# A change to a kernel

A Trainium2 kernel in raw Bass. Each change is traced through the code before it is run; then its result is given, and at the end why.

## The inputs

From the reference program:

~~~python
D_MODEL = 1024
BATCH = 1
SEQ = 512
DEPTH = 2
GRID_W = 64
CTX_LEN = 256
NORM_EPS = 1e-6
HEAD_DIM = D_MODEL // 16
GLA_HEADS = 4
GLA_DV = HEAD_DIM
GLA_DK = HEAD_DIM // 2
GLA_GATE_RANK = 16
GLA_TAU = 16.0
GLA_CHUNK = 64
NAT_HEADS = 4
NAT_DH = HEAD_DIM
NAT_WIN_R = 8
NAT_WIN_C = 16
DIFF_HEADS = 4
DIFF_DH = HEAD_DIM
Q_BLOCK = 128
ROPE_BASE = 10000.0
PEER_HEADS = 8
PEER_NKEYS = 128
PEER_EXPERTS = PEER_NKEYS * PEER_NKEYS
PEER_QDIM = 128
PEER_HALF = PEER_QDIM // 2
PEER_TOPK = 16
PEER_TOKEN_BLOCK = 128
GLA_WIDTH = GLA_HEADS * GLA_DV
NAT_WIDTH = NAT_HEADS * NAT_DH
DIFF_WIDTH = DIFF_HEADS * 2 * DIFF_DH
MIX_WIDTH = GLA_WIDTH + NAT_WIDTH + DIFF_WIDTH
PROJ_SIZES = (GLA_HEADS * GLA_DK, GLA_HEADS * GLA_DK, GLA_WIDTH, GLA_WIDTH, GLA_GATE_RANK, GLA_GATE_RANK,
              NAT_WIDTH, NAT_WIDTH, NAT_WIDTH, DIFF_WIDTH, DIFF_WIDTH, DIFF_WIDTH)
PROJ_WIDTH = sum(PROJ_SIZES)
kernel_name = "hybrid_gla_natten_diffattn_peer_dit"
def setup_inputs(seed: int = 0) -> dict:
    key = jax.random.key(seed)
    ks = jax.random.split(key, 21)
    D = D_MODEL
    def nrm(k, shape, s):
        return jax.random.normal(k, shape, jnp.float32) * s
    return {
        "x": nrm(ks[0], (BATCH, SEQ, D), 1.0),
        "c": nrm(ks[1], (BATCH, D), 1.0),
        "ctx": nrm(ks[2], (BATCH, CTX_LEN, D), 1.0),
        "c_ctx": nrm(ks[3], (D,), 1.0),
        "ada_w": nrm(ks[4], (DEPTH, D, 6 * D), 0.5 * D ** -0.5),
        "ada_b": nrm(ks[5], (DEPTH, 6 * D), 0.01),
        "norm1_g": 1.0 + nrm(ks[6], (DEPTH, D), 0.02),
        "norm2_g": 1.0 + nrm(ks[7], (DEPTH, D), 0.02),
        "w_in": nrm(ks[8], (DEPTH, D, PROJ_WIDTH), D ** -0.5),
        "gla_gate_up": nrm(ks[9], (DEPTH, 2, GLA_GATE_RANK, GLA_HEADS * GLA_DK), GLA_GATE_RANK ** -0.5),
        "gla_gate_b": 1.0 + nrm(ks[10], (DEPTH, 2, GLA_HEADS * GLA_DK), 0.1),
        "gla_norm_g": 1.0 + nrm(ks[11], (DEPTH, GLA_WIDTH), 0.02),
        "nat_rpb": nrm(ks[12], (DEPTH, NAT_HEADS, 2 * NAT_WIN_R - 1, 2 * NAT_WIN_C - 1), 0.1),
        "diff_lambda": nrm(ks[13], (DEPTH, 4, DIFF_DH), 0.1),
        "diff_norm_g": 1.0 + nrm(ks[14], (DEPTH, DIFF_WIDTH), 0.02),
        "w_out": nrm(ks[15], (DEPTH, MIX_WIDTH, D), MIX_WIDTH ** -0.5),
        "peer_wq": nrm(ks[16], (DEPTH, D, PEER_HEADS * PEER_QDIM), D ** -0.5),
        "peer_subkeys": nrm(ks[17], (DEPTH, 2, PEER_NKEYS, PEER_HALF), PEER_HALF ** -0.5),
        "peer_u": nrm(ks[18], (DEPTH, PEER_EXPERTS, D), D ** -0.5),
        "peer_v": nrm(ks[19], (DEPTH, PEER_EXPERTS, D), PEER_HEADS ** -0.5),
        "final_g": 1.0 + nrm(ks[20], (D,), 0.02),
    }
def setup_inputs(seed=0):
    import zlib
    import numpy as np
    out = dict(_drawn_inputs(seed))
    spreads = {}
    factors = {'ada_b': 3.184,
     'norm1_g': 5.821,
     'norm2_g': 15.387,
     'gla_gate_b': 5.074,
     'gla_norm_g': 8.0,
     'nat_rpb': 8.0,
     'diff_lambda': 5.866,
     'diff_norm_g': 37.867,
     'final_g': 8.747}
    for name, (base, spread) in spreads.items():
        noise = np.random.default_rng([zlib.crc32(name.encode()), seed]).standard_normal(out[name].shape)
        drawn = base * np.exp(spread * noise) if base else spread * noise
        out[name] = jnp.asarray(drawn.astype(out[name].dtype))
    for name, factor in factors.items():
        out[name] = (out[name] * factor).astype(out[name].dtype)
    return out
~~~

## The kernel

This version passes the check below. Parts that the changes do not touch are left out, as marked.

~~~python
from contextlib import ExitStack
from math import exp as _exp
import numpy as np
import concourse.bass as bass
from concourse import mybir
ALU = mybir.AluOpType
ACT = mybir.ActivationFunctionType
F32 = mybir.dt.float32
U8 = mybir.dt.uint8
U32 = mybir.dt.uint32
AX_X = mybir.AxisListType.X
P = 128
D = 1024
KD = D // P
DEPTH = 2
# ... lines 16 to 37 left out
RING = 8
# ... lines 39 to 69 left out
    def sem(self, name):
        s = self.stack.enter_context(self.nc.semaphore(f"{self.name}_{name}"))
        self.sems.append(s)
        return s
# ... lines 74 to 107 left out
        self.eng, self.sem, self.count = eng, sem, 0
# ... lines 109 to 122 left out
def ada_strips(nc, m, acc, w, k):
    for strip in range(4):
        mm = nc.tensor.matmul(acc[32 * strip:32 * strip + 2], m.silu[:, :, k], w[:, 512 * strip:512 * strip + 512],
# ... lines 126 to 135 left out
def setup(nc, m, PR, HT, first_w, scratch):
    with Stage(nc, "setup") as st:
# ... lines 138 to 145 left out
        acc = st.ps("acc", [P, 512])
# ... lines 147 to 153 left out
        with nc.Block() as block:
# ... lines 155 to 168 left out
            def _(act):
# ... lines 170 to 186 left out
                for stream in range(2):
                    act.wait_ge(spreads, stream + 1)
                    nc.scalar.activation(sh[:, stream].rearrange("p (a n) -> p a n", a=2), spread[:, 0:2], ACT.Copy).then_inc(shifts, 1)
                act.wait_ge(squared, NT)
            @block.tensor
            def _(pe):
# ... lines 193 to 196 left out
                for k in range(KD):
                    pe.wait_ge(ada[k], 16)
                    ada_strips(nc, m, acc, w[:, k], k).then_inc(used, 1)
# ... lines 200 to 210 left out
            def _(dve):
# ... lines 212 to 221 left out
                for strip in range(4):
                    row = rows[32 * strip:32 * strip + 2]
                    nc.vector.tensor_tensor(row, row, acc[32 * strip:32 * strip + 2], ALU.add).then_inc(added, 1)
# ... lines 225 to 231 left out
def norm_modulate(nc, m, l, gain, which, t0, t1, HT, st, block, ht, rows_of, H=None, after=None, ready=False):
    sc, sh, g, junk = rows_of[:, 0:2], rows_of[:, 2:4], rows_of[:, 4], rows_of[:, 5]
    stat = st.sb("stat", [P, 4, NT])
    own = H is None
    h = st.sb("h", [P, 2, D]) if own else H
    tr = st.ps("htr", [P, 2, 2, 512])
    rows, ssq, mean, root, inv = (st.sem(x) for x in ("mod_rows", "ssq", "mean", "root", "inv"))
    coef, hs, hb, trs, shifts = (st.sem(x) for x in ("coef", "hscaled", "h", "htr", "shifts"))
    ev0, ev1 = ht
    tiles = list(range(t0, t1))
# ... lines 242 to 253 left out
    def _(act):
# ... lines 255 to 260 left out
        for i, t in enumerate(tiles):
            act.wait_ge(trs, i + 1)
            nc.scalar.activation(HT[:, 0:4, t * P:(t + 1) * P], tr[:, i % 2, 0].rearrange("p (k n) -> p k n", n=P),
                                 ACT.Copy).then_inc(ev0, 1)
    @block.vector
    def _(dve):
# ... lines 267 to 280 left out
        def evacuate(i):
            t = tiles[i]
            dve.wait_ge(trs, i + 1)
            nc.vector.tensor_copy(HT[:, 4:8, t * P:(t + 1) * P],
                                  tr[:, i % 2, 1].rearrange("p (k n) -> p k n", n=P)).then_inc(ev1, 1)
        for i, t in enumerate(tiles):
            if own and i >= 2:
                dve.wait_ge(trs, i - 1)
            nc.vector.scalar_tensor_tensor(out=h[:, i % 2 if own else t], in0=m.X[:, t], scalar=stat[:, 3, t:t + 1],
                                           in1=sc[:, 0 if t < CT else 1], op0=ALU.mult, op1=ALU.mult).then_inc(hs, 1)
# ... lines 291 to 294 left out
    def _(pool):
        if not ready:
            pool.wait_ge(shifts, 16 * len(streams))
        for i, t in enumerate(tiles):
            pool.wait_ge(hs, i + 1)
# ... lines 300 to 302 left out
    def _(pe):
        for i, t in enumerate(tiles):
            pe.wait_ge(hb, i + 1)
            if i >= 2:
                pe.wait_ge(ev0, i - 1)
                pe.wait_ge(ev1, i - 1)
# ... lines 309 to 314 left out
def project(nc, m, l, HT, PR, w, scratch):
    last = l == DEPTH - 1
    first = l == 0
    WR, BANKS, AR = PROJ_RING, 3, 2
# ... lines 319 to 322 left out
    with Stage(nc, f"proj{l}") as st:
        acc = st.ps("acc", [P, BANKS, 512])
# ... lines 325 to 337 left out
        with nc.Block() as block:
            def product(pe, i):
# ... lines 340 to 351 left out
                for k in range(KD):
                    mm = nc.tensor.matmul(acc[:, i % BANKS, 0:wd], HT[:, k, t * P:(t + 1) * P], w[:, c % WR, k, 0:wd],
# ... lines 354 to 423 left out
            def _(dve):
                for i, (c, t) in enumerate(work):
                    c0, wd, _ = chunks[c]
                    dve.wait_ge(prods, i + 1)
                    nc.vector.tensor_copy(PR[:, t, c0:c0 + wd], acc[:, i % BANKS, 0:wd]).then_inc(ev, 1)
# ... lines 429 to 441 left out
def build(nc, a, out, stop=None, keep=None):
# ... lines 443 to 450 left out
    with ExitStack() as ctx:
# ... lines 452 to 466 left out
        m.ug = [ctx.enter_context(nc.semaphore(f"u_rows{i}")) for i in range(RING)]
        m.vg = [ctx.enter_context(nc.semaphore(f"v_rows{i}")) for i in range(RING)]
# ... lines 469 to 513 left out
def gla_gates(nc, m, l, PR, QT, KT, B, QW, S, orders):
    with Stage(nc, f"gates{l}") as st:
# ... lines 516 to 520 left out
        U = st.sb("U", [P, 2, 256])
        tr = st.ps("tr", [P, 2, 512])
        Z = st.ps("Z", [P, 2, 1024])
        acc = st.ps("acc", [P, 2, 512])
# ... lines 525 to 530 left out
        with nc.Block() as block:
# ... lines 532 to 536 left out
            def _(pe):
                pe.wait_ge(small, 32)
                nc.tensor.transpose(acc[:, 0, 0:2], brow[:], m.small[0:2, 0:2]).then_inc(btr, 1)
# ... lines 540 to 562 left out
                for i, (d, n) in enumerate(steps):
# ... lines 564 to 569 left out
                    nc.tensor.matmul(acc[:, i % 2, 0:256], KN[:, d, t], PR[:, t, GV:GV + 256],
                                     start=True, stop=True).then_inc(upd, 1)
            @block.scalar
            def _(act):
                for t in range(NT):
                    act.wait_ge(trs, t + 1)
                    act.wait_ge(evg, t + 1)
                    nc.scalar.activation(KT[:, t * P:(t + 1) * P], tr[:, t % 2, P:2 * P], ACT.Copy).then_inc(evk, 1)
# ... lines 578 to 593 left out
                for i, (d, n) in enumerate(steps):
                    act.wait_ge(ktr, i + 1)
                    nc.scalar.activation(KN[:, d, orders[d][n]], tr[:, i % 2, 0:P], ACT.Copy).then_inc(kn, 1)
            @block.vector
            def _(dve):
# ... lines 599 to 603 left out
                nc.vector.tensor_copy(bcol[:], acc[:, 0, 0:2]).then_inc(bready, 1)
# ... lines 605 to 632 left out
                for i, (d, n) in enumerate(steps):
                    t = orders[d][n]
                    dve.wait_ge(upd, i + 1)
                    nc.vector.tensor_tensor(U[:, d], acc[:, i % 2, 0:256], m.block, ALU.mult).then_inc(us, 1)
                    dve.wait_ge(us, i + 1)
                    link(nc.vector.scalar_tensor_tensor(out=S[:, d, n + 1], in0=S[:, d, n], scalar=tot[:, d, t:t + 1],
                                                        in1=U[:, d], op0=ALU.mult, op1=ALU.add))
def level_half(ap, s, half):
    return ap.rearrange("p (n a s) -> p n a s", a=2, s=s)[:, :, half]
def gla_scores(nc, m, l, t0, PR, Y, QT, KT, B, QW, S, orders):
    tiles = [(d, t) for d in range(2) for t in range(t0, NT)]
    n_dir = NT - t0
    BANKS = 6
    OPERANDS_AT, EVACUATE_AT = 1, 3
    with Stage(nc, f"glascore{l}") as st:
# ... lines 648 to 656 left out
        masked, zeroed, subs, absd, decays, khat, qf, qexp, scs, cps, outs, ev0, ev1, chain = (st.sem(x) for x in (
            "masks", "zeroed", "subs", "absd", "decays", "khat", "qf", "qexp", "scores", "copies", "outs", "ev0", "ev1", "chain"))
        head_rows = [slice(32 * h, 32 * h + 32) for h in range(HEADS)]
        with nc.Block() as block:
# ... lines 661 to 667 left out
            def _(act):
# ... lines 669 to 674 left out
                def expand(n):
# ... lines 676 to 680 left out
                    for h, rows in enumerate(head_rows):
                        nc.scalar.activation(Q[rows, n % 2, NLEV - 1, h], QT[rows, t * P:(t + 1) * P], ACT.Copy)
                    act.wait_ge(qf, n + 1)
                    for h, rows in enumerate(head_rows):
                        ins = nc.scalar.activation(Q[rows, n % 2, 0:NLEV - 1, h], QF[rows], ACT.Copy)
# ... lines 686 to 689 left out
                for n in range(len(tiles)):
# ... lines 691 to 694 left out
                    if 0 < n <= n_dir:
                        act.wait_ge(outs, n)
                        nc.scalar.activation(Y[:, tiles[n - 1][1], 0:256], O[:, (n - 1) % 2, 0:256], ACT.Copy).then_inc(ev0, 1)
# ... lines 698 to 707 left out
            def _(pe):
                def output(n):
                    d, t = tiles[n]
                    pe.wait_ge(cps, NLEV * (n + 1))
                    if n >= 2:
                        pe.wait_ge(*((ev0, n - 1) if n - 2 < n_dir else (ev1, n - 1 - n_dir)))
# ... lines 714 to 736 left out
            def _(dve):
# ... lines 738 to 754 left out
                def evacuate(n):
                    d, t = tiles[n]
                    if d == 1:
                        dve.wait_ge(outs, n + 1)
                        if n == n_dir:
                            dve.wait_ge(ev0, n_dir)
                        nc.vector.tensor_tensor(Y[:, t, 0:256], Y[:, t, 0:256], O[:, n % 2, 0:256], ALU.add).then_inc(ev1, 1)
# ... lines 762 to 802 left out
def attention(nc, m, l, PR, Y, kind):
# ... lines 804 to 816 left out
    with Stage(nc, f"{kind}{l}") as st:
# ... lines 818 to 847 left out
        with nc.Block() as block:
# ... lines 849 to 934 left out
            def _(act):
                for t in range(NT):
# ... lines 937 to 940 left out
                    for half in range(2):
                        rows = slice(64 * half, 64 * half + 64)
                        ins = nc.scalar.activation(QT[rows, :, half, t * P:(t + 1) * P],
                                                   S[rows, t % 2, 0:CQ * P].rearrange("p (c n) -> p c n", n=P),
                                                   ACT.Copy, scale=64 ** -0.5)
# ... lines 946 to 966 left out
                def final(u):
# ... lines 968 to 970 left out
                    nc.scalar.activation(Y[:, t, y0 + h * dv:y0 + (h + 1) * dv], O[:, u % 2, 0:dv], ACT.Copy, scale=factor)
# ... lines 972 to 976 left out
                for u in range(N):
# ... lines 978 to 983 left out
                    nc.scalar.activation(AT[:, u % 2, 0:n], tr[:, 0, 0:n], ACT.Copy).then_inc(eva, 1)
# ... lines 985 to 1163 left out
            at = link.mark(nc.vector.tensor_tensor(s.hot[:], stretch(s.partf[:, half, heads].rearrange("p (n o) -> p n o", o=1), TOPK),
                                                   bcast(s.iota, 1, HH * TOPK), ALU.is_equal))
            yield
            link.hold(at)
            hot = s.hot[:].rearrange("p (h k) j -> p h k j", h=HH)
            at = link.mark(nc.vector.tensor_tensor(hot, hot, bcast(s.idxf[:, half, a:a + HH], 2, TOPK), ALU.mult))
            yield
            link.hold(at)
            at = link.mark(nc.vector.tensor_reduce(s.sel[:, half, heads], s.hot[:], AX_X, ALU.add))
            yield
        link.hold(at)
        at = link.mark(nc.vector.scalar_tensor_tensor(out=s.sel[:, 2, heads], in0=s.sel[:, 0, heads], scalar=float(NKEYS),
                                                      in1=s.sel[:, 1, heads], op0=ALU.mult, op1=ALU.add))
        yield
        link.hold(at)
        at = link.mark(nc.vector.tensor_scalar(s.chosen[:, place, heads], s.sel[:, 2, heads], float(l * EXPERTS), None, ALU.add))
        yield
        link.hold(at)
        nc.vector.tensor_copy(s.expert[:, place, heads], s.chosen[:, place, heads]).then_inc(sems.chosen, 1)
    dve.wait_ge(sems.soft, j + 1)
    soft = s.soft[:].rearrange("p (h k) -> p h k", k=TOPK)
    at = link.mark(nc.vector.tensor_reduce(s.sums[:, 0], soft, AX_X, ALU.add))
    yield
    link.hold(at)
    at = link.mark(nc.vector.reciprocal(s.sums[:, 1], s.sums[:, 0]))
    yield
    link.hold(at)
    nc.vector.tensor_tensor(s.gate[:, place].rearrange("p (h k) -> p h k", k=TOPK), soft,
                            stretch(s.sums[:, 1].rearrange("p (h o) -> p h o", o=1), TOPK), ALU.mult).then_inc(sems.gated, 1)
def retrieve(nc, dve, link, s, sems, ps, l, j, place):
    for h in range(PH):
        yield from search(nc, dve, link, s, sems, ps, PH * j + h)
    yield from select(nc, dve, link, s, sems, l, j, place)
def softmax_exp(nc, act, s, sems, j):
    act.wait_ge(sems.shifted, j + 1)
    nc.scalar.activation(s.soft[:], s.soft[:], ACT.Exp).then_inc(sems.soft, 1)
def search_sems(st):
    sems = Model()
    sems.queries, sems.keyed, sems.searched, sems.shifted, sems.soft, sems.chosen, sems.gated, sems.chain = (
        st.sem(x) for x in ("queries", "keyed", "searched", "shifted", "soft", "chosen", "gated", "chain"))
    return sems
def experts(nc, m, l, t0, Y, out):
    tiles = list(range(NT - HIDDEN, NT)) + list(range(CT, NT - HIDDEN)) + list(range(t0, CT))
    T = len(tiles)
    n_heads = T * HEADS
    rstat = m.rstat
    GROUPS, GROUP = 32, 4
    RGROUPS = RING // GROUP
    u_rows, v_rows = (m.a[n].rearrange("l e d -> (l e) d") for n in ("peer_u", "peer_v"))
    more = l + 1 < DEPTH
    CW = 256
    CHUNKS = 6 * D // CW
    MOD_AT, MOD_ADD = [4, 10, 16, 22], [56, 104]
# ... lines 1217 to 1223 stand in the diff
    LENT = ALONE // (2 * RING)
    SIDE_STEP, HELD = 6, 6
    SCORES_AT = {0: 0, 20: 1}
    U_ALL, V_ALL = T * SLOTS, T * SLOTS
    TAIL = V_ALL - SLOTS - LAG
    streams = [0, 1] if t0 < CT else [0]
    norm_streams = [0, 1] if t0 < CT else [1]
    with Stage(nc, f"experts{l}") as st:
        s = Model()
        s.U, s.V = st.sb("U", [P, RING, D]), st.sb("V", [P, RING, D])
        w_out, wq = s.U, s.V
        s.H = Y
        s.QT = st.sb("QT", [P, NT, PH, P])
        rows = s.QT[:, 1:NT].rearrange("p t h n -> p t (h n)")
        n_s = len(norm_streams)
        g, sc, sh = rows[:, 0], rows[:, 1:1 + n_s], rows[:, 1 + n_s:1 + 2 * n_s]
        lent = st.sb("lent", [P, KD * TOK])
        HT = lent[:].rearrange("p (k n) -> p k n", n=TOK)
        s.spread, s.part_out = lent[:, 0:P * 32], lent[:, P * 32:P * 32 + D]
        s.G = st.sb("G", [P, 2, D])
        gate_row = s.G
        turn_out = st.sb("YT", [P, 2, KD, P])
        s.ada = turn_out[:].rearrange("p a k n -> p (a k n)").rearrange("p (k c) -> p k c", c=CW)
        s.rows = st.sb("adarows", [2, 2 * CW])
        half_out = st.sb("half", [P, 2, 512])
        gain, s.sub = st.sb("gain", [P, 512]), st.sb("sub", [P, NKEYS])
        stat = st.sb("stat", [P, 3, NT])
        s.val, s.idx = st.sb("val", [P, 2, PH, TOPK]), st.sb("idx", [P, 2, PH, TOPK], U32)
        s.top, s.pos = st.sb("top", [P, PH, TOPK]), st.sb("pos", [P, PH, TOPK], U32)
        s.rest, s.cand = st.sb("rest", [P, 2, NKEYS]), st.sb("cand", [P, 256])
        sub_rows = s.cand[:, 0:NKEYS].rearrange("n (s d) -> n s d", s=2)
        s.idxf, s.part, s.partf = st.sb("idxf", [P, 2, PH, TOPK]), st.sb("part", [P, 2, SLOTS], U32), st.sb("partf", [P, 2, SLOTS])
        s.hot, s.sel = st.sb("hot", [P, SLOTS // 2, TOPK]), st.sb("sel", [P, 3, SLOTS])
        s.soft, s.sums = st.sb("soft", [P, SLOTS]), st.sb("sums", [P, 2, PH])
        s.chosen, s.expert, s.gate = st.sb("chosen", [P, 2, SLOTS]), st.sb("expert", [P, 2, SLOTS], U32), st.sb("gate", [P, 2, SLOTS])
        s.turned = st.sb("turned", [P, 2, P], U32)
        s.dots, s.gelu, s.w = st.sb("dots", [P, 2, SLOTS]), st.sb("gelu", [P, SLOTS]), st.sb("w", [P, SLOTS])
        s.iota = m.iota
        acc = st.ps("acc", [P, 2, 2, 512])
        ps = st.ps("keys", [P, 2, 512])
        tr = st.ps("tr", [P, 512])
        mod = st.ps("mod", [P, 512])
        out_acc, turn = acc[:, 0], acc[:, 1]
        sems = search_sems(st)
        ug, vg = m.ug, m.vg
        st.gathers = ug + vg
        gains, w_in, gate_in, key_in, wq_in, coef_in, shift_in = (st.sem(x) for x in (
            "gains", "wout", "gatein", "keyin", "wq", "coefin", "shiftin"))
        w_in2, wq_in2 = st.sem("wout2"), st.sem("wq2")
        means, roots, normed, coefs, ytrs, turns, ev0, ev1, prods, scaled1, added1 = (st.sem(x) for x in (
            "means", "roots", "normed", "coefs", "subtr", "turns", "ev0", "ev1", "prods", "resid", "xadded"))
        squared, mean, root, hs, qprods, qev, subbed = (st.sem(x) for x in (
            "squared", "mean", "root", "h", "qprods", "qev", "subbed"))
        dots, gelus, weights, sums, scaled, zeroed, gates = (st.sem(x) for x in (
            "dots", "gelus", "weights", "vsums", "scaled", "zeroed", "gates"))
        xdone, next_rows, next_shift, next_coef, next_sq, next_mean, next_root, next_hs = (st.sem(x) for x in (
            "xdone", "nextrows", "nextshift", "nextcoef", "nextsq", "nextmean", "nextroot", "nexth"))
# ... lines 1281 to 1286 stand in the diff
            order += [("y", i), ("h", i - 1)]
        order += [("h", T - 1)]
        place = {what: n for n, what in enumerate(order)}
        between = {0: [], 1: [("y", 2)], 2: [("h", 1), ("y", 3)]}
        for i in range(3, T):
            between[i] = [("h", i - 1)] + ([("y", i + 1)] if i + 1 < T else [])
        next_w = s.QT[:, 0:4].rearrange("p (b t) h n -> p b (t h n)", b=2).rearrange("p b (k n) -> p b k n", k=KD)
        next_sc, next_sh = (s.QT[:, x].rearrange("p h n -> p (h n)") for x in (4, 5))
        next_g = lent[:, P * 32 + D:P * 32 + 2 * D]
        next_h = Y[:, 0]
        next_HT = Y[:, NT - HIDDEN:NT].rearrange("p t d -> p (t d)").rearrange("p (k n) -> p k n", k=KD)
        next_out = half_out[:].rearrange("p a (b n) -> p (a b) n", b=2)
        WIDTHS = [240] * 12 + [PROJ - 12 * 240]
        ROWS_AT = 4 * (T - 1)
        units = [(c, i) for c in range(2) for i in range(HIDDEN - 1)] + [(c, HIDDEN - 1) for c in range(2)]
        units += [(c, i) for c in range(2, len(WIDTHS)) for i in range(HIDDEN)]
        EARLY_UNITS = 2 * (HIDDEN - 1)
        last_unit = {c: max(u for u, x in enumerate(units) if x[0] == c) for c in range(len(WIDTHS))}
        UNITS_AT = [11, 11, 12, 12, 13, 13] + [g for g in range(15, 32) for _ in range(2)]
        BEFORE = len(UNITS_AT)
        TAIL_UNITS_AT = [2 + 2 * n for n in range(len(units) - BEFORE)]
        TURN_AT = [8, 9, 11, 14]
# ... lines 1309 to 1314 stand in the diff
            return [tr[:], mod[:]] if i == 0 else [acc[:, 0, 0], acc[:, 0, 1]]
        def token(k):
            return 32 * (k % GROUP) + k // GROUP
        def u_count(n):
            return 16 * (n // RING + 1 + (LENT if n >= SLOTS else 0))
        def in_u_ring(v):
            return v < ALONE and v // RING % 2 == 1 or v >= TAIL and (v - TAIL) // RING % 2 == 1
        def v_slot(v):
            b = v % RING
            if v < ALONE:
                turn, ring_of = v // (2 * RING) + 1, s.U if in_u_ring(v) else s.V
                return (ring_of[:, b], ug[b], 16 * (SLOTS // RING + turn)) if in_u_ring(v) else (ring_of[:, b], vg[b], 16 * turn)
            if v < TAIL:
                return s.V[:, b], vg[b], 16 * (v // RING - LENT + 1)
            q = (v - TAIL) // (2 * RING) + 1
            if in_u_ring(v):
                return s.U[:, b], ug[b], 16 * (U_ALL // RING + LENT + q)
            return s.V[:, b], vg[b], 16 * (TAIL // RING - LENT + q)
        with nc.Block() as block:
            @block.gpsimd
            def _(pool):
                pool.wait_ge(prods, 2 * T)
                def ask_u(j, k):
                    n = j * SLOTS + k
                    if k in (0, SLOTS // 2):
                        pool.wait_ge(sems.chosen, 2 * j + 1 + 2 * k // SLOTS)
                    if SLOTS <= n < SLOTS + RING:
                        pool.wait_ge(sums, (ALONE - 2 * RING + k) // GROUP + 1)
                    elif n >= RING:
                        pool.wait_ge(dots, n - RING + 1)
                    pool.indirect_dma_start(s.U[:, n % RING], None, u_rows, bass.IndirectOffsetOnAxis(
                        ap=s.expert[:, j % 2, k:k + 1], axis=0)).then_inc(ug[n % RING], 16)
                def ask_v(v):
                    i, e = v // SLOTS, token(v % SLOTS)
                    if v == 0:
                        pool.wait_ge(qprods, 2 * T)
                    if v % SLOTS == 0:
                        pool.wait_ge(turned, i + 1)
                    if v % GROUP == 0:
                        if RING <= v < 2 * RING:
                            pool.wait_ge(dots, SLOTS - RING + v % RING + GROUP)
                        elif TAIL + RING <= v < TAIL + 2 * RING:
                            pool.wait_ge(dots, U_ALL - RING + v % RING + GROUP)
                        elif 2 * RING <= v < ALONE or v >= TAIL + 2 * RING:
                            pool.wait_ge(sums, v // GROUP - 2 * RGROUPS + 1)
                        elif v >= ALONE:
                            pool.wait_ge(sums, v // GROUP - RGROUPS + 1)
                    into, done, _ = v_slot(v)
                    pool.indirect_dma_start(into, None, v_rows, bass.IndirectOffsetOnAxis(
                        ap=s.turned[:, i % 2, e:e + 1], axis=0)).then_inc(done, 16)
                for j in range(T):
                    for k in range(SLOTS):
                        ask_u(j, k)
# ... lines 1368 to 1371 left out
                        elif j >= 2 and (j - 1) * SLOTS + k - LAG >= SLOTS + RING:
                            ask_v((j - 1) * SLOTS + k - LAG)
                    if j == 0:
                        for v in range(RING, ALONE):
# ... lines 1376 to 1378 left out
                for v in range(V_ALL - 2 * RING, V_ALL):
# ... lines 1380 to 1382 left out
            def _(sp):
# ... lines 1384 to 1391 left out
                for x, stream in enumerate(norm_streams):
                    sp.dma_start(sc[:, x], row_bcast(mod_row(m, l, 1 - stream, 4))).then_inc(coef_in, 16)
                for x, stream in enumerate(norm_streams):
                    sp.dma_start(sh[:, x], row_bcast(mod_row(m, l, 1 - stream, 3))).then_inc(shift_in, 16)
                for half, sem in ((0, wq_in), (1, wq_in2)):
                    cols = slice(512 * half, 512 * half + 512)
                    sp.dma_start(wq[:, :, cols], m.a["peer_wq"][l].rearrange("(k p) n -> p k n", p=P)[:, :, cols]).then_inc(sem, 16)
                sp.wait_ge(scaled1, 2 * T)
                for stream in streams:
                    sp.dma_start(s.G[:, stream], row_bcast(mod_row(m, l, stream, 5))).then_inc(gates, 16)
                if not more:
                    sp.wait_ge(qprods, 2 * T)
                    sp.dma_start(final_g, row_bcast(m.a["final_g"])).then_inc(final_in, 16)
                    for i, t in enumerate(tiles):
                        sp.wait_ge(next_hs, i + 1)
                        sp.dma_start(out[0, (t - CT) * P:(t - CT + 1) * P], Y[:, t]).then_inc(final_out, 16)
                    sp.wait_ge(final_out, 16 * T)
                if more:
                    sp.wait_ge(prods, 2 * T)
                    w, b = m.ada_w[l + 1].rearrange("(k p) n -> p k n", p=P), m.ada_b[l + 1:l + 2]
                    for i in range(CHUNKS):
                        if i:
                            sp.wait_ge(modded, i)
                        sp.dma_start(s.ada, w[:, :, i * CW:(i + 1) * CW]).then_inc(adas, 16)
                        if i % 2 == 0:
                            if i:
                                sp.wait_ge(stored, 16 * (i // 2))
                            if i == ROWS_AT:
                                sp.wait_ge(sems.searched, PH * T)
                                sp.dma_start(next_g, row_bcast(m.a["norm1_g"][l + 1])).then_inc(next_rows, 16)
                                sp.dma_start(next_sc, row_bcast(mod_row(m, l + 1, 0, 1))).then_inc(next_rows, 16)
                                sp.dma_start(next_sh, row_bcast(mod_row(m, l + 1, 0, 0))).then_inc(next_shift, 16)
                            for row in range(2):
                                sp.dma_start(s.rows[row:row + 1], b[:, i * CW:(i + 2) * CW]).then_inc(rows_in, 16)
                        else:
                            sp.wait_ge(added, i // 2 + 1)
                            sp.dma_start(m.mods[l + 1][:, (i - 1) * CW:(i + 1) * CW], s.rows[:]).then_inc(stored, 16)
                    sp.wait_ge(stored, 16 * (CHUNKS // 2))
                sp.wait_ge(gates, 16 * len(streams))
            @block.scalar
            def _(act):
                def evacuate(kind, i):
                    act.wait_ge(turns, place[kind, i] + 1)
                    nc.scalar.activation(turned_into(kind, i)[:, 0:4], turn[:, 0].rearrange("p (k n) -> p k n", n=P),
                                         ACT.Copy).then_inc(ev0, 1)
                def square(i):
                    act.wait_ge(added1, 2 * i + 2)
                    nc.scalar.activation(Y[:, tiles[i]], m.X[:, tiles[i]], ACT.Square, accum_out=stat[:, 0, i:i + 1]).then_inc(squared, 1)
                def square_root(i):
                    act.wait_ge(mean, i + 1)
                    nc.scalar.activation(stat[:, 2, i:i + 1], stat[:, 1, i:i + 1], ACT.Sqrt).then_inc(root, 1)
                def queries(i):
                    for b, bank in enumerate(query_banks(i)):
# ... lines 1445 to 1450 stand in the diff
                evacuate("y", 1)
                square(0)
                square_root(0)
                evacuate("h", 0)
                queries(0)
                for i in range(1, T):
                    for what in between[i]:
                        evacuate(*what)
# ... lines 1459 to 1464 stand in the diff
                    queries(i)
                def load_chunk(c):
                    cols = slice(240 * c, 240 * c + WIDTHS[c])
                    act.dma_start(next_w[:, c % 2, :, 0:WIDTHS[c]], m.w_in[l + 1].rearrange("(k p) n -> p k n", p=P)[
                        :, :, cols]).then_inc(next_win[c % 2], 16)
                def next_square(i):
                    act.wait_ge(xdone, i + 1)
                    if i:
                        act.wait_ge(next_sq, i)
                    nc.scalar.activation(half_out[:].rearrange("p a n -> p (a n)"), m.X[:, tiles[i]], ACT.Square,
                                         accum_out=stat[:, 0, i:i + 1]).then_inc(next_sq, 1)
                def next_norm(i):
                    act.wait_ge(next_mean, i + 1)
                    nc.scalar.activation(stat[:, 2, i:i + 1], stat[:, 1, i:i + 1], ACT.Sqrt).then_inc(next_root, 1)
                    act.wait_ge(next_turns, i + 1)
                    for half in range(2):
                        nc.scalar.activation(next_HT[:, 4 * half:4 * half + 4, i * P:(i + 1) * P],
                                             ps[:, half].rearrange("p (k n) -> p k n", n=P), ACT.Copy).then_inc(next_ht, 1)
                def next_unit(u):
                    c, i = units[u]
                    act.wait_ge(next_prods, u + 1)
                    if u >= 4:
                        act.wait_ge(next_stored[u % 4], 16 * (u // 4))
                    else:
                        act.wait_ge(next_sq, HIDDEN)
                    nc.scalar.activation(next_out[:, u % 4, 0:WIDTHS[c]], ps[:, u % 2, 0:WIDTHS[c]], ACT.Copy).then_inc(next_ev, 1)
                    act.wait_ge(next_ev, u + 1)
                    act.dma_start(m.pr[i * P:(i + 1) * P, 240 * c:240 * c + WIDTHS[c]],
                                  next_out[:, u % 4, 0:WIDTHS[c]]).then_inc(next_stored[u % 4], 16)
                    if u == last_unit[c] and c + 2 < len(WIDTHS):
                        load_chunk(c + 2)
                zero = m.iota[:, 0:1]
                nc.scalar.activation(s.spread, stretch(zero, P * 32), ACT.Copy).then_inc(zeroed, 1)
                for j in range(T + 1):
                    if j:
                        act.wait_ge(dots, SLOTS * j)
                        if j > 1:
                            act.wait_ge(weights, j - 1)
                        nc.scalar.activation(s.gelu[:], s.dots[:, (j - 1) % 2], ACT.Gelu_apprx_tanh).then_inc(gelus, 1)
                        act.wait_ge(wtr, j)
                        act.wait_ge(zeroed, 1)
                        act.wait_ge(sums, GROUPS * (j - 1))
                        for c in range(GROUP):
# ... lines 1508 to 1513 stand in the diff
                            act.wait_ge(next_mean, i + 1)
                            nc.scalar.activation(stat[:, 2, i:i + 1], stat[:, 1, i:i + 1], ACT.Sqrt).then_inc(next_root, 1)
                    if j == 1:
                        softmax_exp(nc, act, s, sems, 1)
                    if 0 < j < T - 1:
                        softmax_exp(nc, act, s, sems, j + 1)
                    if more and j == T - 1:
                        act.wait_ge(sems.searched, PH * T)
                        load_chunk(0)
                        load_chunk(1)
                        for i in range(HIDDEN - 1):
                            next_square(i)
                        next_norm(0)
                        next_norm(1)
                        next_square(HIDDEN - 1)
                        for i in range(2, HIDDEN - 1):
                            next_norm(i)
                        for u in range(BEFORE):
                            if u == EARLY_UNITS:
                                next_norm(HIDDEN - 1)
                            next_unit(u)
                    if more and j == T:
                        for u in range(BEFORE, len(units)):
                            next_unit(u)
                        for b in range(4):
                            act.wait_ge(next_stored[b], 16 * ((len(units) - b + 3) // 4))
            @block.tensor
            def _(pe):
                def transposes(kind, i):
                    n = place[kind, i]
                    if n:
                        pe.wait_ge(ev0, n)
                        pe.wait_ge(ev1, n)
                    if kind == "h":
                        pe.wait_ge(hs, i + 1)
                    for k in range(KD):
                        if kind == "y" and k == KD // 2:
                            pe.wait_ge(normed, i + 1)
                        mm = nc.tensor.transpose(turn[:, k // 4, (k % 4) * P:(k % 4 + 1) * P],
                                                 Y[:, tiles[i], k * P:(k + 1) * P], m.ident)
                    mm.then_inc(turns, 1)
                def project_out(i, half):
                    n = place["y", i]
                    pe.wait_ge(ev0, n + 1)
                    pe.wait_ge(ev1, n + 1)
                    if i == 0:
                        pe.wait_ge(w_in if half == 0 else w_in2, 16)
                    else:
                        pe.wait_ge(scaled1, 2 * i - 1 + half)
                    for k in range(KD):
                        mm = nc.tensor.matmul(out_acc[:, half], turn_out[:, i % 2, k], w_out[:, k, half * 512:(half + 1) * 512],
                                              start=k == 0, stop=k == KD - 1)
                    mm.then_inc(prods, 1)
                def queries(i, banks=(0, 1)):
                    n = place["h", i]
                    pe.wait_ge(ev0, n + 1)
                    pe.wait_ge(ev1, n + 1)
# ... lines 1571 to 1645 left out
                def beside(j, g):
# ... lines 1647 to 1652 left out
                    if more and g in MOD_AT:
# ... lines 1654 to 1666 left out
                    if more and j == T - 1:
# ... lines 1668 to 1679 left out
                def weighted_sum(i, g):
                    if g == 0:
                        pe.wait_ge(spread, i + 1)
                        if i >= 2:
                            pe.wait_ge(scaled, i - 1)
# ... lines 1685 to 1688 left out
                    for half in range(2):
                        for c in range(GROUP):
                            e = 32 * c + g
                            mm = nc.tensor.matmul(acc[32 * c:32 * c + 32, i % 2, half], s.spread[:, e * 32:e * 32 + 32],
# ... lines 1693 to 1706 left out
                for j in range(2, T + 1):
                    for g in range(GROUPS if j < T else GROUPS + behind):
# ... lines 1709 to 1712 left out
                        elif more and g in TAIL_UNITS_AT:
# ... lines 1714 to 1718 left out
            def _(dve):
# ... lines 1720 to 1728 left out
                def evacuate(kind, i):
                    dve.wait_ge(turns, place[kind, i] + 1)
                    nc.vector.tensor_copy(turned_into(kind, i)[:, 4:8], turn[:, 1].rearrange("p (k n) -> p k n", n=P)).then_inc(ev1, 1)
# ... lines 1732 to 1740 left out
                def normalise(i):
# ... lines 1742 to 1750 left out
                    nc.vector.tensor_tensor(Y[:, t], Y[:, t], sh[:, x], ALU.add).then_inc(hs, 1)
# ... lines 1752 to 1793 left out
                    pass
                def add_out(j):
                    dve.wait_ge(sums, GROUPS * (j + 1))
                    if j == 0:
                        dve.wait_ge(gates, 16 * len(streams))
                    if j:
                        dve.wait_ge(xdone, j)
                    stream = 1 if tiles[j] < CT else 0
                    nc.vector.tensor_tensor(s.part_out, acc[:, j % 2].rearrange("p a b -> p (a b)"), s.G[:, stream],
                                            ALU.mult).then_inc(scaled, 1)
                    yield
                    dve.wait_ge(scaled, j + 1)
                    nc.vector.tensor_tensor(m.X[:, tiles[j]], m.X[:, tiles[j]], s.part_out, ALU.add).then_inc(xdone, 1)
                def weigh(j):
                    dve.wait_ge(gelus, j + 1)
                    dve.wait_ge(sems.gated, j + 1)
                    if j:
                        dve.wait_ge(wtr, j)
                    nc.vector.tensor_tensor(s.w[:], s.gate[:, j % 2], s.gelu[:], ALU.mult).then_inc(weights, 1)
                def next_norm(k):
                    if k == COEF_AT:
                        dve.wait_ge(next_rows, 32)
                        nc.vector.scalar_tensor_tensor(out=next_sc, in0=next_sc, scalar=1.0, in1=next_g,
                                                       op0=ALU.add, op1=ALU.mult).then_inc(next_coef, 1)
                    elif k in MEAN_AT:
                        i = MEAN_AT.index(k)
                        dve.wait_ge(next_sq, i + 1)
                        nc.vector.tensor_scalar(stat[:, 1, i:i + 1], stat[:, 0, i:i + 1], 1.0 / D, EPS, ALU.mult, ALU.add).then_inc(next_mean, 1)
                    elif k in SHIFT_AT:
                        i = SHIFT_AT.index(k)
                        dve.wait_ge(next_root, i + 1)
                        if i:
                            dve.wait_ge(next_turns, i)
                        else:
                            dve.wait_ge(next_coef, 1)
                            dve.wait_ge(next_shift, 16)
                        link(nc.vector.reciprocal(stat[:, 1, i:i + 1], stat[:, 2, i:i + 1]))
                        link(nc.vector.scalar_tensor_tensor(out=next_h, in0=m.X[:, tiles[i]], scalar=stat[:, 1, i:i + 1], in1=next_sc,
                                                            op0=ALU.mult, op1=ALU.mult))
                        nc.vector.tensor_tensor(next_h, next_h, next_sh, ALU.add).then_inc(next_hs, 1)
                def close(i, part):
                    if part == 0:
                        dve.wait_ge(next_sq, i + 1)
                        nc.vector.tensor_scalar(stat[:, 1, i:i + 1], stat[:, 0, i:i + 1], 1.0 / D, EPS, ALU.mult, ALU.add).then_inc(next_mean, 1)
                    else:
                        dve.wait_ge(next_root, i + 1)
                        link(nc.vector.reciprocal(stat[:, 1, i:i + 1], stat[:, 2, i:i + 1]))
                        dve.wait_ge(final_in, 16)
                        nc.vector.scalar_tensor_tensor(out=Y[:, tiles[i]], in0=m.X[:, tiles[i]], scalar=stat[:, 1, i:i + 1], in1=final_g,
                                                       op0=ALU.mult, op1=ALU.mult).then_inc(next_hs, 1)
                for j in range(T):
                    finding = retrieve(nc, dve, link, s, sems, ps, l, j + 1, (j + 1) % 2) if j + 1 < T else iter(())
                    adding = add_out(j - 2) if j >= 2 else iter(())
# ... lines 1847 to 1853 stand in the diff
                            weigh(j - 1)
                        if k in (OUT_AT, OUT_AT + 2):
                            next(adding, None)
                        elif k == TURNED_AT:
                            dve.wait_ge(etr, j + 1)
                            nc.vector.tensor_copy(s.turned[:, j % 2], tr[:, 0:P]).then_inc(turned, 1)
                        elif k >= SIDE_AT and (j or (k - SIDE_AT) % SIDE_STEP == 0):
                            next(finding, None)
                        if more and j == T - 1:
                            next_norm(k)
                        if not more and j >= 2 and k in CLOSE_AT:
                            close(j - 2, CLOSE_AT.index(k))
                        if more and k in MOD_ADD:
                            i = 2 * j + MOD_ADD.index(k)
                            dve.wait_ge(modded, 2 * (i + 1))
                            dve.wait_ge(rows_in, 32 * (i + 1))
                            nc.vector.tensor_tensor(s.rows[:], s.rows[:], mod[0:2], ALU.add).then_inc(added, 1)
                    if j == 0:
                        for _ in range(HELD):
                            next(finding, None)
                        weigh(0)
                        for _ in finding:
                            pass
                weigh(T - 1)
                for j in (T - 2, T - 1):
                    for _ in add_out(j):
                        pass
                    if not more:
                        close(j, 0)
                        close(j, 1)
def kernel(**inputs):
    import numpy as _np
    import concourse.bacc as _bacc
    from concourse import mybir as _mybir
    from concourse.bass_utils import run_bass_kernel_spmd as _run
    nc = _bacc.Bacc("TRN2", target_bir_lowering=False, num_devices=1)
    arrays, args = {}, {}
    for name, a in list(inputs.items()) + list(shape_constants().items()):
        a = _np.ascontiguousarray(a)
        arrays[f"in_{name}_dram"] = a
        args[name] = nc.dram_tensor(f"in_{name}_dram", a.shape, _mybir.dt.from_np(a.dtype), kind="ExternalInput").ap()
    out = nc.dram_tensor("out_dram", (1, SEQ, D), F32, kind="ExternalOutput").ap()
    build(nc, args, out)
    r = _run(nc, [arrays], core_ids=[0])
    return r.results[0]["out_dram"]
~~~

## The check

Each version is built for the chip and then run in the instruction-level simulator with its race detector on. The run must end, and the outputs must be finite and agree with the reference within bounds. A version can fail by a data race, a semaphore race, a deadlock, NaN or inf, wrong values, a read of memory that it has not written, or a refusal by the build. The simulator fills memory that was never written with NaN and refuses most reads of bytes that still belong to an earlier tile.

## Change 1, to the kernel above

~~~diff
--- before.py
+++ after.py
@@ -1217,7 +1217,7 @@
     STEP_AT, SIDE_AT = [0, 4, 8, 12], 8
     QUERIES_AT = [1, 5, 9, 13]
     EXPERTS_AT, WEIGHTS_AT, WTR_AT = 9, 2, 1
-    OUT_AT, TURNED_AT = 28, 48
+    OUT_AT, TURNED_AT, HELD_AT = 28, 48, 40
     AHEAD_AT = {0: [76 + 4 * n for n in range(RING)], 1: [96 + 4 * n for n in range(RING)]}
     LEAD, LAG = RING // 2, RING
     ALONE = 5 * RING
@@ -1281,6 +1281,7 @@
         next_turns, next_ht, next_prods, next_ev = (st.sem(x) for x in ("nextturns", "nextht", "nextprods", "nextev"))
         next_win, next_stored = [st.sem(f"nextw{b}") for b in range(2)], [st.sem(f"nextst{b}") for b in range(4)]
         etr, wtr, turned, spread = (st.sem(x) for x in ("etr", "wtr", "turned", "spread"))
+        held_h = st.sem("heldh")
         adas, rows_in, modded, added, stored = (st.sem(x) for x in ("adas", "rowsin", "modded", "added", "stored"))
         order = [("y", 0), ("y", 1), ("h", 0), ("y", 2), ("h", 1), ("y", 3), ("h", 2)]
         for i in range(4, T):
@@ -1309,6 +1310,8 @@
         MEAN_AT, SHIFT_AT, COEF_AT = [24, 30, 36, 46], [27, 33, 39, 49], 6
         CLOSE_AT = [OUT_AT + 12, OUT_AT + 16]
         final_g, final_in, final_out = next_g, st.sem("finalin"), st.sem("finalout")
+        def h_bank(j):
+            return acc[:, 1 if j < 2 else j % 2].rearrange("p a b -> p (a b)")
         def turned_into(kind, i):
             return turn_out[:, i % 2] if kind == "y" else HT[:, :, tiles[i] * P:(tiles[i] + 1) * P]
         def query_banks(i):
@@ -1445,6 +1448,8 @@
                         act.wait_ge(qprods, 2 * i + b + 1)
                         nc.scalar.activation(s.QT[:, i, 4 * b:4 * b + 4], bank.rearrange("p (h n) -> p h n", n=P),
                                              ACT.Copy).then_inc(qev, 1)
+                def hold_h(j):
+                    nc.scalar.activation(h_bank(j), s.H[:, tiles[j]], ACT.Copy).then_inc(held_h, 1)
                 act.wait_ge(means, 1)
                 nc.scalar.activation(rstat[:, 2, 0:n_heads], rstat[:, 1, 0:n_heads], ACT.Sqrt).then_inc(roots, 1)
                 evacuate("y", 0)
@@ -1459,6 +1464,10 @@
                     square(i)
                     square_root(i)
                 evacuate("h", T - 1)
+                act.wait_ge(ev0, len(order))
+                act.wait_ge(ev1, len(order))
+                act.wait_ge(hs, 1)
+                hold_h(0)
                 softmax_exp(nc, act, s, sems, 0)
                 act.wait_ge(hs, T)
                 for i in range(1, T):
@@ -1508,6 +1517,10 @@
                             into = bass.AP(s.spread.tensor, s.spread.offset + c * 32 * 32, [[KD * TOK, P], [33, 32]])
                             ins = nc.scalar.activation(into, tr[:, P + 32 * c:P + 32 * c + 32], ACT.Copy)
                         ins.then_inc(spread, 1)
+                        if j < T:
+                            if j >= 2:
+                                act.wait_ge(scaled, j - 1)
+                            hold_h(j)
                     for i in [j - 2] if 2 <= j < T else [T - 2, T - 1] if j == T else []:
                         if not more:
                             next_square(i)
@@ -1847,7 +1860,10 @@
                     for k in range(SLOTS):
                         n = j * SLOTS + k
                         dve.wait_ge(ug[n % RING], u_count(n))
-                        nc.vector.tensor_tensor_reduce(out=s.U[:, n % RING], in0=s.U[:, n % RING], in1=s.H[:, tiles[j]],
+                        if k == (0 if j < 2 else HELD_AT):
+                            dve.wait_ge(held_h, j + 1)
+                        h = h_bank(j) if j < 2 or k >= HELD_AT else s.H[:, tiles[j]]
+                        nc.vector.tensor_tensor_reduce(out=s.U[:, n % RING], in0=s.U[:, n % RING], in1=h,
                                                        scale=1.0, scalar=0.0, op0=ALU.mult, op1=ALU.add,
                                                        accum_out=s.dots[:, j % 2, k:k + 1]).then_inc(dots, 1)
                         if j >= 2 and k == WEIGHTS_AT:
~~~

### Trace

1. The diff, in order.
- `HELD_AT = 40` is added.
- A semaphore `held_h` is added.
- `h_bank(j)` names two of the four PSUM banks of `acc` [P,2,2,512]: `acc[:, 1]` for j = 0, 1, and `acc[:, j % 2]` from j = 2.
- `hold_h(j)` on ScalarE copies `s.H[:, tiles[j]]` (1024 fp32) into `h_bank(j)` and increments `held_h`.
- `hold_h(0)` goes after `evacuate("h", T - 1)`, behind waits on `ev0`, `ev1` and `hs`.
- `hold_h(j)` for 1 <= j < T follows the `spread` increment of trip j, with `scaled >= j - 1` waited from j = 2.
- VectorE's dot product takes `in1` from the bank for all k (j < 2) or for k >= 40, behind `held_h >= j + 1`.

2. Legality. `tensor_tensor_reduce` has `in0` in SBUF (`s.U`), `in1` in PSUM, and outputs in SBUF. The Trainium skill's PSUM page allows VectorE at most one tensor input from PSUM, and there is exactly one. The ScalarE write is fp32, which the 4-byte write rule accepts. The 4 KiB span covers two adjacent banks; `add_out` already reads the same span through the same rearrangement. The skill does not state a one-bank limit for ScalarE, only for a matmul. Shapes agree at [P, 1024]. Space does not grow, and one semaphore is added.

3. Is `acc[:, 1]` free for `hold_h(0)`? It is `turn`, written by `transposes` and drained by `evacuate` on ScalarE (`ev0`) and VectorE (`ev1`). `order` holds every y and h, and each evacuation increments each count once. The new waits at `len(order)` therefore cover the last reader on both engines, and through `turns` the last PE write. The later `queries(i)` use `return [tr[:], mod[:]] if i == 0 else [acc[:, 0, 0], acc[:, 0, 1]]`, and `project_out` uses `acc[:, 0]`. Neither touches bank pair 1. The data, `Y[:, tiles[0]]`, comes from `normalise(0)`, covered by `hs >= 1`.

4. Can those waits hang? ScalarE now needs the last `ev1` before `softmax_exp(..., 0)`. If VectorE waited on `sems.soft` for tile 0 before its last evacuation, there would be a cycle. The VectorE order there lies in left-out lines 1752 to 1793. What is printed: ScalarE already evacuates ("h", T-1) before that softmax, so every `normalise` and all earlier evacuations had to precede a `soft` wait. Only the single final evacuation remains unplaced. This leaves some doubt and no shown fault.

5. Trip j = 1. `hold_h(1)` overwrites `acc[:, 1]`, which VectorE read in pass 0. ScalarE has executed `act.wait_ge(dots, SLOTS * j)` = all dots of tile 0, so the overwrite is ordered. The concurrent PE work is `weighted_sum(0)`, into `acc[.., 0, ..]`: other banks. Its source is ready by `act.wait_ge(hs, T)`.

6. Does VectorE hang at pass 1, k = 0, on `held_h >= 2`? `hold_h(1)` comes behind `wtr >= 1`, which needs `weigh(0)`, issued before pass 1. The gathers of pass 1 already wait: `pool.wait_ge(sums, (ALONE - 2 * RING + k) // GROUP + 1)`, and those sums need `spread` 1. Thus the transposition of the weights cannot depend on a dot of pass 1. Also the end of pass 0 waits for `soft` 2, issued after `hold_h(1)` in ScalarE order; `hold_h(1)` adds no new wait, so that path is as open as before.

7. Trip j = 2. `h_bank(2)` = `acc[:, 0]`, which holds the sums of tile 0. `add_out(0)` reads it at k = 28 of pass 2 and increments `scaled` to 1. `hold_h(2)` waits for `scaled >= 1`; `add_out` itself waited for `sums >= 32`, hence PE's last write. PE is then on `weighted_sum(1)`, in `acc[:, 1]`. That one began only after `spread >= 2`, and ScalarE incremented it after `dots >= 2 * SLOTS`, so the held copy of tile 1 was fully read.

8. When does PE next write `acc[:, 0]`? In `weighted_sum(2)`, whose first group does `pe.wait_ge(spread, i + 1)` = 3. `spread` 3 comes in ScalarE's trip 3 after `act.wait_ge(dots, SLOTS * j)` with j = 3, so all reads of the held copy of tile 2 are over. `held_h` also precedes those reads, so the ScalarE write is ordered before PE's. For j = 3 the banks swap: `add_out(1)` frees `acc[:, 1]` at `scaled` 2, `hold_h(3)` waits for 2, PE works in `acc[:, 0]`. The pattern repeats up to T - 1. At j = T there is no hold, by `if j < T`. The tail's `add_out(T - 2)` reads the pair opposite to `h_bank(T - 1)`.

9. Does a leftover copy pollute the sums? ScalarE writes do not change `has_written`. The start flag of `weighted_sum` is on a left-out line; however tile 0 already started on a pair holding old query results, so a first group that merely accumulated would have been wrong before this change too. The start mechanism does not depend on the bank being zero.

10. Could the new `scaled` wait form a cycle in passes j >= 2? VectorE must reach k = 28. Before that it needs `gelus` j (issued before the hold), PE results and gathers; the `spread` PE needs also precedes the hold. The one later ScalarE item VectorE wants is `softmax_exp(j + 1)`, at the end of `select`, after eight `search` runs. `finding` advances once per k from 8, so 20 steps precede k = 28. The softmax input `shifted` and the yields of `search` are in left-out lines, but eight heads plus the long `select` chain make 20 steps short of that point. At k = 40 `held_h >= j + 1` is met: `hold_h(0..j)` gives j + 1. In the last layer `next_square(j - 2)` and `next_mean` follow the hold, and `close` part 0 at k = 40 comes after the wait. No cycle appears.

11. Is `Y` overwritten under the held read? `next_h = Y[:, 0]` is written by VectorE in pass T - 1, after it waited on the hold of that earlier tile. `next_HT` is written by ScalarE after `hold_h(T - 1)`; its tiles were held in earlier trips, closed by `dots`. `close(j - 2)` writes an older tile, whose hold VectorE has waited for.

12. Values: an fp32 Copy is the same data, so the dots do not change. `held_h` has only ScalarE increments and VectorE waits, in rising order.

13. Weighing: the riskiest new access is `hold_h(j)` writing the pair that `add_out(j - 2)` reads and `weighted_sum(j)` will write. It is closed by `act.wait_ge(scaled, j - 1)` on one side and `spread` after `dots` on the other. The remaining doubt is the unseen VectorE order before pass 0. The forecast is a pass.

Verdict before the run: it passes the check (chance of passing: 83 in 100).

### Result

The version deadlocked.

~~~text
DeadlockException: Deadlock detected!
simulate(): machine quiescent with 13 timeline(s) still parked — deadlock:
  Core 0: DVE waits for ACT, ACT waits for DVE.
  Core 0: DVE is stuck at I-18023 (TensorScalarPtr, kernel.py:1834): experts0_nextsq (Sem151) is 0 and must be >= 1. ACT I-10737 (Activation, kernel.py:1483) would add 1, but comes 3 instructions after I-10732, where ACT is stuck; 3 more instructions would add to it.
  Core 0: ACT is stuck at I-10732 (Activation, kernel.py:1452): experts0_scaled (Sem158) is 3 and must be >= 4. DVE I-18042 (TensorTensor, kernel.py:1815) would add 1, but comes 14 instructions after I-18023, where DVE is stuck; 2 more instructions would add to
~~~

## Trying a fix

The message, cut at its end, has DVE at I-18023 needing `experts0_nextsq` 1 and ACT at I-10732, inside `hold_h`, needing `experts0_scaled` 4. That is `hold_h(5)`, with T = 6. In pass T - 1 of a layer with `more`, VectorE waits for `next_sq` at k = 24, `MEAN_AT[0]`, while `add_out(3)` raises `scaled` to 4 only at k = 28. The change put `act.wait_ge(scaled, j - 1)` before `load_chunk(0)`, `load_chunk(1)` and `next_square(0)`, the three instructions counted. A repair must issue the early squares and norms before that wait, yet, if it keeps this hold, hold before VectorE's k = 40. Directly after `next_square(HIDDEN - 1)` fits: that call already waits for `xdone` 4, which follows `scaled` 4. Trips below T - 1, and the last layer, have no such `next_norm`.

~~~diff
--- before.py
+++ after.py
@@ -1518,5 +1518,5 @@
                             ins = nc.scalar.activation(into, tr[:, P + 32 * c:P + 32 * c + 32], ACT.Copy)
                         ins.then_inc(spread, 1)
-                        if j < T:
+                        if j < T and not (more and j == T - 1):
                             if j >= 2:
                                 act.wait_ge(scaled, j - 1)
@@ -1540,4 +1540,6 @@
                         next_norm(1)
                         next_square(HIDDEN - 1)
+                        act.wait_ge(scaled, T - 2)
+                        hold_h(T - 1)
                         for i in range(2, HIDDEN - 1):
                             next_norm(i)
~~~

`next_square(0)` now precedes the wait for `scaled`. VectorE's k = 39 step already waits for `next_root` 3, issued by `next_norm(2)` behind the moved hold, so `held_h` 6 at k = 40 adds no cycle. `Y[:, 1]` is written neither by `next_h` nor by `next_HT`, and `held_h` keeps its count and order. The bank pair stays closed by `scaled` and `spread`. The remaining risk is a race that the deadlock hid, most likely in the last layer or on a left-out line. Chance of passing: 88 in 100.

The patched version passed the check.

The run confirms that the deadlock is gone in every layer; it was not made on a chip. The patch cures the fault and keeps every held copy; it gives up only an early place for the last one, now behind `next_norm(1)` and `next_square(HIDDEN - 1)`. "A repair must issue the early squares and norms before that wait" is too wide: before k = 28 VectorE needs only `next_square(0)` and the root of `next_norm(0)`.

## Why change 1 failed

The rule comes from the code: each engine's program order plus its waits. Before the change no `scaled` wait stood ahead of `next_square(0)`; the wait inside it is for `xdone` >= 1, set in pass 2. A chip would hang too (not run): the Trainium skill's page on debugging hangs lists an unsatisfiable set of semaphore waits as a cause.

The trace in hindsight. Step 10 went wrong. It asked about exactly this cycle and answered "The one later ScalarE item VectorE wants is `softmax_exp(j + 1)`". That list was not checked against `if more and j == T - 1: next_norm(k)`, where VectorE also wants `next_sq` and `next_root`. The step did examine `next_square` and `close`, but only for the last layer, where the wait falls at k = 40, after 28. For the layer with `more`, the printed `MEAN_AT = [24, 30, 36, 46]` beside `OUT_AT` = 28 shows 24 < 28, and ScalarE's `next_square(i)` loop is printed after the new hold.

Step 8's "The pattern repeats up to T - 1" is false in that layer for the same reason: in its pass T - 1 the `scaled` wait, where the change put it, cannot be met. In the patched version it can. Step 11 touched pass T - 1 for overwrites only. The doubt that steps 4 and 13 carried, about the order before pass 0, was not where the failure lay.

To carry over. When a wait is added on one engine ahead of existing work, list everything that the other engine needs from that work, directly or through a third engine, before it reaches the awaited increment, comparing loop positions in each special trip and each branch such as `more`.
